# A change to a kernel

A Trainium2 kernel in raw Bass. Each change is traced through the code before it is run; then its result is given, and at the end why.

## The inputs

From the reference program:

~~~python
D_MODEL = 1024
BATCH = 1
SEQ = 256
DEPTH = 2
N_A_LAYERS = DEPTH // 2
N_B_LAYERS = DEPTH - N_A_LAYERS
N_DENSE = (DEPTH + 1) // 2
N_MOE = DEPTH // 2
RMS_EPS = 1e-6
A_HEADS = 4
A_INNER = D_MODEL
A_HEAD_DIM = A_INNER // A_HEADS
A_CONV = 4
A_CHUNK = 64
B_HEADS = 16
B_HEAD_DIM = D_MODEL // B_HEADS
B_KV_GROUPS = 4
B_REP = B_HEADS // B_KV_GROUPS
CMP_LEN = 32
CMP_STRIDE = 16
CMP_HIDDEN = 256
SEL_BLOCK = 64
SEL_TOPN = 16
WINDOW = 512
NSA_Q_BLOCK = 32
FORCED_SCORE = 1e4
FFN_DENSE = 2816
N_EXPERTS = 8
TOP_K = 2
FFN_EXPERT = 3584
FFN_TOKEN_BLOCK = 128
kernel_name = "yoco_mlstm_nsa_moe_block"
_drawn_inputs = setup_inputs
def setup_inputs(seed: int = 0) -> dict:
    key = jax.random.key(seed)
    ks = jax.random.split(key, 24)
    f32 = jnp.float32
    def nrm(k, shape, s):
        return jax.random.normal(k, shape, f32) * s
    D = D_MODEL
    HD = B_HEADS * B_HEAD_DIM
    GD = B_KV_GROUPS * B_HEAD_DIM
    i_bias = nrm(ks[4], (N_A_LAYERS, A_HEADS), 0.1)
    f_bias = jnp.linspace(3.0, 6.0, A_HEADS, dtype=f32)[None, :] + nrm(ks[5], (N_A_LAYERS, A_HEADS), 0.1)
    return {
        "x": nrm(ks[0], (BATCH, SEQ, D), 1.0),
        "norm_mix": 1.0 + nrm(ks[1], (DEPTH, D), 0.02),
        "norm_ffn": 1.0 + nrm(ks[2], (DEPTH, D), 0.02),
        "a_w_in": nrm(ks[3], (N_A_LAYERS, D, 4 * A_INNER + 2 * A_HEADS), D ** -0.5),
        "a_b_gate": jnp.concatenate([i_bias, f_bias], axis=-1),
        "a_conv": nrm(ks[6], (N_A_LAYERS, A_CONV, 2 * A_INNER), A_CONV ** -0.5),
        "a_norm_h": 1.0 + nrm(ks[7], (N_A_LAYERS, A_INNER), 0.02),
        "a_w_out": nrm(ks[8], (N_A_LAYERS, A_INNER, D), A_INNER ** -0.5),
        "norm_kv": 1.0 + nrm(ks[9], (D,), 0.02),
        "b_w_kv": nrm(ks[10], (D, 6 * GD), D ** -0.5),
        "b_cmp_pos": nrm(ks[11], (CMP_LEN, 2, B_HEAD_DIM), 0.02),
        "b_cmp_w1": nrm(ks[12], (2, CMP_LEN * B_HEAD_DIM, CMP_HIDDEN), (CMP_LEN * B_HEAD_DIM) ** -0.5),
        "b_cmp_w2": nrm(ks[13], (2, CMP_HIDDEN, B_HEAD_DIM), CMP_HIDDEN ** -0.5),
        "b_w_q": nrm(ks[14], (N_B_LAYERS, D, HD + 3 * B_HEADS), D ** -0.5),
        "b_b_gate": nrm(ks[15], (N_B_LAYERS, 3 * B_HEADS), 0.02),
        "b_w_out": nrm(ks[16], (N_B_LAYERS, HD, D), HD ** -0.5),
        "f_w_gu": nrm(ks[17], (N_DENSE, D, 2 * FFN_DENSE), D ** -0.5),
        "f_w_down": nrm(ks[18], (N_DENSE, FFN_DENSE, D), FFN_DENSE ** -0.5),
        "m_router": nrm(ks[19], (N_MOE, D, N_EXPERTS), D ** -0.5),
        "m_w_gu": nrm(ks[20], (N_MOE, N_EXPERTS, D, 2 * FFN_EXPERT), D ** -0.5),
        "m_w_down": nrm(ks[21], (N_MOE, N_EXPERTS, FFN_EXPERT, D), FFN_EXPERT ** -0.5),
        "norm_final": 1.0 + nrm(ks[22], (D,), 0.02),
    }
def setup_inputs(seed=0):
    import zlib
    import numpy as np
    out = dict(_drawn_inputs(seed))
    spreads = {}
    factors = {'norm_kv': 2.724, 'b_cmp_pos': 3.321, 'b_b_gate': 5.025, 'norm_final': 2.824}
    for name, (base, spread) in spreads.items():
        noise = np.random.default_rng([zlib.crc32(name.encode()), seed]).standard_normal(out[name].shape)
        drawn = base * np.exp(spread * noise) if base else spread * noise
        out[name] = __import__('jax').numpy.asarray(drawn.astype(out[name].dtype))
    for name, factor in factors.items():
        out[name] = (out[name] * factor).astype(out[name].dtype)
    return out
~~~

## The kernel

This version passes the check below. Parts that the changes do not touch are left out, as marked.

~~~python
import concourse.bass as bass
from concourse import mybir
from contextlib import ExitStack
P = 128
D, T = 1024, 256
NT, KD = T // P, D // P
HA, DA = 4, 256
HB, DB, G, R = 16, 64, 4, 4
NC_, CL, CS = 15, 32, 16
CH = 256
FD, NE, FE = 2816, 8, 3584
EPS = 1e-6
NEG = -1e30
ORDER = [(t, g) for half in (0, 2) for t in (1, 0) for g in (half, half + 1)]
FIRST_T = ORDER[0][0]
SLOT = 2048
RAW, EXTRA, SPLIT = 8, 3, 4
RING = RAW + EXTRA
UP_SLOTS, DOWN_SLOTS = 28, 14
JOB_SLOTS = UP_SLOTS + DOWN_SLOTS
PAIRS, PAIRS_MAX = NE // 2, NE // 2 + 4
CAP_B = 64
COLS = 2 * PAIRS_MAX + 2
# ... lines 24 to 29 stand in the diff
C_CONV = C_GAIN + 56
C_BIF = C_CONV + 64
C_BG = C_BIF + 2
C_POS = C_BG + 48
C_W2 = C_POS + 32
C_WS = C_W2 + 256
WS = 72
C_END = C_WS + KD * WS
def trunk(nc, x, packed, wts, moe, norm_ffn1, norm_final, out):
    F32, FR, I32 = mybir.dt.float32, mybir.dt.float32r, mybir.dt.int32
    ALU, ACT, AX = mybir.AluOpType, mybir.ActivationFunctionType, mybir.AxisListType
    ctx = ExitStack()
    ctx.enter_context(nc.allow_non_contiguous_dma("weights"))
    edge = [(nc.sbuf_base + 31) // 32 * 32]
    def sb(name, shape, dt=F32, at=None):
        size = 4
        for n in shape[1:]:
            size *= n
        if at is None:
            at = edge[0]
            edge[0] = (at + size + 31) // 32 * 32
        return nc.alloc_sbuf_tensor_at(name, list(shape), dt, offset=at), at
    raw, raw_at = sb("raw", [P, RAW, SLOT])
    w_hi, _ = sb("w_hi", [P, SPLIT, SLOT], FR)
    w_lo, _ = sb("w_lo", [P, RAW, SLOT], FR, raw_at)
    xs, _ = sb("xs", [P, NT, D])
    xn, xn_at = sb("xn", [P, NT, D])
    ht_hi, ht_at = sb("ht_hi", [P, KD, T], FR)
    ht_lo, _ = sb("ht_lo", [P, KD, T], FR)
    at_hi, a0 = sb("at_hi", [P, 22 * T], FR)
    at_lo, _ = sb("at_lo", [P, 22 * T], FR)
    arena_end = edge[0]
# ... lines 62 to 141 left out
    B = [ctx.enter_context(nc.psum_tensor(f"bank{i}", [P, 512], F32)) for i in range(8)]
# ... lines 143 to 165 left out
    s_g, s_silu, s_u, s_mul = sem("gate_half"), sem("silu_done"), sem("up_half"), sem("act_done")
    s_tp, s_tph, s_tpl = sem("act_transposed"), sem("at_hi_ready"), sem("at_lo_ready")
    s_kva, s_kvd = sem("kv_copied_act"), sem("kv_copied_dve")
    s_xf, s_xch = sem("blocks_ready"), sem("blocks_hi")
    s_hid, s_hidt, s_hidc = sem("hidden_ready"), sem("hidden_transposed"), sem("hidden_t_copied")
    s_w2, s_kc = sem("compressed"), sem("compressed_copied")
    s_qc = sem("q_copied")
    s_ng, s_ngb, s_nge = sem("nsa_gates"), sem("nsa_gates_biased"), sem("nsa_gates_exp")
    s_cs, s_cb, s_ce, s_cp = sem("cmp_scores"), sem("cmp_biased"), sem("cmp_exp"), sem("cmp_probs")
    s_ct, s_ctc = sem("cmp_transposed"), sem("cmp_t_copied")
    s_as, s_ab, s_ae = sem("att_scores"), sem("att_biased"), sem("att_exp")
    s_cf, s_sca, s_scd = sem("coefficients_ready"), sem("att_scaled_act"), sem("att_scaled_dve")
    s_at, s_atc, s_av = sem("att_transposed"), sem("att_t_copied"), sem("att_out")
    s_aoh, s_aol = sem("att_out_hi"), sem("att_out_lo")
    s_hgx = sem("gained")
    s_lg, s_le, s_lex = sem("logits"), sem("logits_shifted"), sem("logits_exp")
    s_lgt, s_lgc = sem("logits_turned"), sem("logits_copied")
    s_selm, s_rank, s_tab = sem("chosen"), sem("ranked"), sem("jobs_ready")
    s_sel, s_gs, s_sgc = sem("one_hot"), sem("places"), sem("places_copied")
    s_ga, s_gr, s_gt = sem("gathered"), sem("gathered_copied"), sem("gathered_transposed")
    s_gah, s_gal = sem("gathered_hi"), sem("gathered_lo")
    s_gc, s_gates = sem("place_gates_copied"), sem("token_gates_ready")
    s_gab, s_grb, s_gtb, s_gb = sem("b_gathered"), sem("b_gathered_copied"), sem("b_gathered_transposed"), sem("b_rows_ready")
    s_bsilu, s_bact = sem("b_silu_done"), sem("b_act_done")
    s_bt, s_bat = sem("b_act_transposed"), sem("b_at_ready")
    s_yh, s_yl, s_yb, s_scat, s_fin = sem("y_hi_ready"), sem("y_lo_ready"), sem("b_y_ready"), sem("scattered"), sem("final_ready")
    QK0, V0, O0, WO0 = 0, 8, 12, 16
    FF0, DN0, KV0, W10, VV0, BO0, N0 = 20, 42, 53, 59, 65, 67, 71
    Q_SLOT = (57, 58, 63, 64)
    def job_slot(e, s):
        return moe[e, s, :, :].rearrange("e p n -> p (e n)")
    def splits_before(n):
# ... lines 198 to 205 stand in the diff
        r = max((n - N0 - UP_SLOTS) // (2 * JOB_SLOTS), 0)
        return splits_before(n) + r * (-JOB_SLOTS % SPLIT)
    def hi_free(n):
        p = n - 1
        while not is_split(p) or hi_order(p) > hi_order(n) - SPLIT:
            p -= 1
        return p + 1
    def hi_freed(i, n):
        if isinstance(i, int):
            return hi_free(n + i * (2 * JOB_SLOTS))
        return i * (2 * JOB_SLOTS) + (hi_free(n + 4 * JOB_SLOTS) - 4 * JOB_SLOTS)
    TURNS = [n % RAW for n in range(N0 - RAW, N0 - 4)] + [RAW, RAW + 1] + [n % RAW for n in range(N0 - 4, N0)] + [RAW + 2]
    EXTRA_FREE = (VV0 + 2, VV0 + 2, N0)
    ROUND = 2 * JOB_SLOTS
    def buffer(n):
        if n < N0:
            return n % RAW
        r = max((n - N0 - UP_SLOTS) // ROUND, 0)
        return TURNS[(n - N0 + r * (-ROUND % RING)) % RING]
    N_TABLE = N0 + UP_SLOTS + 5 * ROUND
    load_count, load_after, last_in = [], [], {}
    for n in range(N_TABLE):
        b = buffer(n)
        before = last_in.get(b)
        load_after.append(before + 1 if before is not None else EXTRA_FREE[b - RAW] if b >= RAW else 0)
        load_count.append(16 if before is None else load_count[before] + 16)
        last_in[b] = n
    def landing(i, n):
        if isinstance(i, int):
            return load_count[n + i * ROUND]
        step = load_count[n + 3 * ROUND] - load_count[n + 2 * ROUND]
        return i * step + (load_count[n + 2 * ROUND] - 2 * step)
    def freed(i, n):
        if isinstance(i, int):
            return load_after[n + i * ROUND]
        return i * ROUND + (load_after[n + 2 * ROUND] - 2 * ROUND)
    def slot_raw(n):
        b = buffer(n)
        return raw[:, b, :] if b < RAW else more[b - RAW][:, :]
    def slot_lo(n):
        b = buffer(n)
        return w_lo[:, b, :] if b < RAW else more_lo[b - RAW][:, :]
    def weights(buf, n, b):
        at = w_hi[:, hi_order(n) % SPLIT, :] if buf is w_hi else slot_raw(n) if buf is raw else slot_lo(n)
        return at.rearrange("p (a b) -> p a b", b=b)
    def head(n):
        t, g = ORDER[n // R]
        return t, R * g + n % R
    def cmp_tile(i):
        return FIRST_T if i == 0 else 1 - FIRST_T
    def conv_bank(s, b):
        return B[s % 3][:, b * 256:b * 256 + 256] if s else B[6 + b][:, 0:256]
    def num_banks(h):
        return (B[4], B[5]) if h == HA - 1 else (B[6], B[7])
    def tile_ready(engine, sem_, c, t, n):
        if t == 0:
            engine.wait_ge(sem_, c + 1)
# ... lines 263 to 273 stand in the diff
    @block.sync
    def _(sp):
        def load(n, src, i=0):
            if n >= RAW:
                sp.wait_ge(s_used, freed(i, n))
            sp.dma_start(slot_raw(n), src).then_inc(landed[buffer(n)], 16)
        sp.dma_start(xs[:, 0, :], x[0, 0:P, :]).then_inc(s_x[0], 16)
        sp.dma_start(xs[:, 1, :], x[0, P:T, :]).then_inc(s_x[1], 16)
        for n in range(N0):
            load(n, wts[n, :, :])
            if n == 0:
                sp.dma_start(pk[:], packed).then_inc(s_pk, 16)
        for s in range(UP_SLOTS):
            load(N0 + s, job_slot(slice(0, 1), s))
        sp.wait_ge(s_tab, 1)
# ... lines 289 to 301 stand in the diff
            e_b = expert(i * 2 + 2)
            phase_loads(i, N0 + UP_SLOTS, e_b, expert(i * 2 + 1))
            phase_loads(i, N0 + UP_SLOTS + JOB_SLOTS, expert(i * 2 + 3), e_b)
        for i in range(PAIRS - 2):
            round_loads(i)
        with sp.Fori(PAIRS - 2, rounds) as i:
            round_loads(i)
        e_b = expert(rounds * 2 + 2)
        phase_loads(rounds, N0 + UP_SLOTS, e_b, expert(rounds * 2 + 1))
        phase_loads(rounds, N0 + UP_SLOTS + JOB_SLOTS, None, e_b)
        sp.wait_ge(s_used, rounds * (2 * JOB_SLOTS) + (N0 + UP_SLOTS + JOB_SLOTS))
        sp.dma_start(gfb[:], norm_final.partition_broadcast(P).rearrange("p a d -> p (a d)")).then_inc(s_gfb, 16)
        for n in range(4):
            t, half = divmod(n, 2)
            w = slice(half * 512, half * 512 + 512)
            sp.wait_ge(s_fin, n + 1)
            sp.dma_start(out[0, t * P:(t + 1) * P, w], xn[:, t, w]).then_inc(s_out, 16)
        sp.wait_ge(s_out, 16 * 4)
    @block.gpsimd
    def _(pool):
        n = [0]
        g = nc.gpsimd
        def step(ins):
            n[0] += 1
            ins.then_inc(s_pc, 1)
            pool.wait_ge(s_pc, n[0])
        step(g.memset(ident[:], 0.0))
        step(g.affine_select(out=ident[:], in_=ident[:], compare_op=ALU.not_equal, fill=1.0, base=0,
                             pattern=[[-1, P]], channel_multiplier=1))
        step(g.memset(consts[:, 0:1], -0.5))
        step(g.memset(consts[:, 1:2], 1.0))
# ... lines 333 to 400 left out
    def _(act):
# ... lines 402 to 458 left out
        for s in range(8):
            split_to(s + AHEAD)
# ... lines 461 to 469 left out
        split_to(V0 + AHEAD)
# ... lines 471 to 475 left out
        for c in range(2):
            split_to(V0 + 2 * c + 1 + AHEAD)
# ... lines 478 to 496 left out
        for h in range(HA):
            if h == 3:
                head_out(3)
            split_to(O0 + h + AHEAD)
# ... lines 501 to 504 left out
        split_to(WO0 + AHEAD - 1)
# ... lines 506 to 521 left out
        for c in range(6):
            n = FF0 + 4 * c
            width = 512 if c < 5 else 256
            split_to(n + (1 if c < 5 else 0) + AHEAD)
# ... lines 526 to 533 left out
            split_to(n + (3 if c < 5 else 1) + AHEAD)
        dense_high(5)
        split_to(KV0 - 1 + AHEAD)
# ... lines 537 to 539 left out
        for i in range(4):
            split_to(KV0 + i + AHEAD)
# ... lines 542 to 554 left out
        def q_copied(i):
            split_to(Q_SLOT[i] + AHEAD)
# ... lines 557 to 561 left out
        for c in range(2):
            split_to(W10 + 2 * c + 1 + AHEAD)
# ... lines 564 to 613 left out
        for n in range(2 * HB):
            first = sc[:, n % SC, 0:P * (head(n)[0] + 1)]
            act.wait_ge(s_cf, n + 1)
            a(first, first, ACT.Copy, scale=coef[:, 0, n:n + 1]).then_inc(s_sca, 1)
# ... lines 618 to 652 left out
        def gathered_rows(h, bank, a_job):
            act.wait_ge(s_ga, a_job * 2 + (h + 1))
            a(rows_g[:, h * 512:(h + 1) * 512], bank[:, :], ACT.Copy).then_inc(s_gr, 1)
        def gathered_high(h, bank, a_job):
            act.wait_ge(s_gt, a_job * 2 + (h + 1))
            a(ht_hi[:, 2 * h:2 * h + 2, :].rearrange("p k (o t) -> p (k o) t", o=2),
              bank[:, :].rearrange("p (k t) -> p k t", k=4), ACT.Copy).then_inc(s_gah, 1)
# ... lines 660 to 670 left out
        for h in range(2):
            gathered_rows(h, B[h], 0)
        for h in range(2):
            gathered_high(h, B[4 + h], 0)
        places_copied(0, 0)
        def phase(i, first, up, up_plus, down, gather, gather_job):
            paired = up is not None and down is not None
            length = (UP_SLOTS if up is not None else 0) + (DOWN_SLOTS if down is not None else 0)
            nxt = [TURN]
            def split(m):
                while nxt[0] <= min(m, length - 1 + (TURN if gather is not None else 0)):
                    n = first + nxt[0]
                    if is_split(n):
                        act.wait_ge(landed[buffer(n)], landing(i, n))
                        act.wait_ge(s_used, hi_freed(i, n))
                        a(w_hi[:, hi_order(n) % SPLIT, :], slot_raw(n), ACT.Copy).then_inc(s_hi, 1)
                    nxt[0] += 1
            def used(m):
                act.wait_ge(s_used, i * (2 * JOB_SLOTS) + (first + m + 1))
            def high_a(c, plus):
                act.wait_ge(s_tp, (i + plus) * 7 + (11 + c + 1))
                a(at_hi[:, 4 * c * P:(4 * c + 4) * P], B[4 + c % 2][:, :], ACT.Copy).then_inc(s_tph, 1)
            def silu_b(c):
                if c >= 2:
                    act.wait_ge(s_bact, i * 7 + (c - 1))
                a(sgb[:, c % 2, :], B[0][:, 0:256], ACT.Silu).then_inc(s_bsilu, 1)
            def turned_b(c):
                act.wait_ge(s_bt, i * 7 + (c + 1))
                src = B[4 + c % 2][:, 0:256].rearrange("p (b o t) -> p o b t", b=2, o=2)
                a(at_b[:, 4 * c:4 * c + 4, :].rearrange("p (o b) t -> p o b t", o=2), src, ACT.Copy).then_inc(s_bat, 1)
            for m in range(DOWN_SLOTS):
                c, h = divmod(m, 2)
                if up is None:
                    if m == 0:
# ... lines 705 to 731 stand in the diff
                    if up == 0 and m == gather + 3:
# ... lines 733 to 744 stand in the diff
                    for h in range(2):
                        if h == 0:
                            act.wait_ge(s_y, i + (9 + 1))
                        else:
                            used(length - 1)
                        a(y_hi[:, h * 512:(h + 1) * 512], B[2 + h][:, :], ACT.Copy, scale=gcol[:, 0:1]).then_inc(s_yh, 1)
                else:
                    used(length - 1)
                    a(y_b[:], B[0 if up is None else 2][:, :], ACT.Copy, scale=gcol[:, 1:2]).then_inc(s_yb, 1)
            if up is not None:
                split(length - 1 + TURN)
        phase(0, N0, 0, 0, None, 3, 1)
        act.wait_ge(s_tab, 1)
        rounds = act.value_load(tab[0:1, 0:1], min_val=PAIRS - 1, max_val=PAIRS_MAX - 1)
        def both_phases(i):
            phase(i, N0 + UP_SLOTS, 1, 0, 0, 3, i * 2 + 2)
            phase(i, N0 + UP_SLOTS + JOB_SLOTS, 0, 1, 1, 3, i * 2 + 3)
        for i in range(PAIRS - 2):
            both_phases(i)
        with act.Fori(PAIRS - 2, rounds) as i:
            both_phases(i)
        phase(rounds, N0 + UP_SLOTS, 1, 0, 0, None, None)
        phase(rounds, N0 + UP_SLOTS + JOB_SLOTS, None, 0, 1, None, None)
        for n in range(4):
            t, half = divmod(n, 2)
            w = slice(half * 512, half * 512 + 512)
            act.wait_ge(s_xu, rounds * 8 + (17 + n))
            a(junk[:, t, w], xs[:, t, w], ACT.Square, scale=D ** -0.5,
              accum_out=stats[:, 56 + 2 * t + half:57 + 2 * t + half]).then_inc(s_sq, 1)
    @block.vector
    def _(dve):
# ... lines 776 to 818 left out
        def residual(stage, banks, last_slot, parts=range(4)):
            for n in parts:
                b = banks[n]
                t, half = divmod(n, 2)
# ... lines 823 to 830 left out
        first = slice(0, SLOT // 2), slice(SLOT // 2, SLOT)
        v.tensor_tensor(w_lo[:, 0, first[0]], raw[:, 0, first[0]], w_hi[:, 0, first[0]].bitcast(F32), ALU.subtract).then_inc(s_half0, 1)
        ht_low(0, 0, pairs=(0, 1))
        v.tensor_tensor(w_lo[:, 0, first[1]], raw[:, 0, first[1]], w_hi[:, 0, first[1]].bitcast(F32), ALU.subtract).then_inc(s_lo, 1)
# ... lines 835 to 854 left out
        for s in range(8):
            split_to(s + AHEAD)
# ... lines 857 to 875 left out
        split_to(V0 + AHEAD - 1)
# ... lines 877 to 881 left out
        split_to(O0 + AHEAD - 1)
# ... lines 883 to 900 left out
        for h in range(HA):
            if h + 1 < HA:
                weighted(h + 1)
            if h < 3:
                split_to(O0 + h + AHEAD)
# ... lines 906 to 936 left out
        for c in range(6):
            n = FF0 + 4 * c
            width = 512 if c < 5 else 256
            split_to(n + (1 if c < 5 else 0) + AHEAD)
            if c:
                dense_low(c - 1)
            split_to(n + (3 if c < 5 else 1) + AHEAD)
# ... lines 944 to 951 left out
        split_to(KV0 - 2 + AHEAD)
# ... lines 953 to 956 left out
        def token_blocks():
            for c in range(2):
# ... lines 959 to 961 left out
                for g in range(G):
                    src = ct[:, c, g, :]
                    blocks = bass.AP(src.tensor, src.offset, [list(src.ap[0]), [2, 16], [CS, NC_]])
# ... lines 965 to 972 left out
        for i in range(4):
            split_to(KV0 + i + AHEAD)
# ... lines 975 to 986 left out
        split_to(Q_SLOT[2] + AHEAD)
# ... lines 988 to 1033 left out
        def head_scale(n):
# ... lines 1035 to 1041 left out
            last = sc[:, n % SC, lk:2 * lk]
            v.tensor_scalar(last, last, coef[:, 1, n:n + 1], None, ALU.mult).then_inc(s_scd, 1)
# ... lines 1044 to 1131 left out
        def ids(first, n):
            return iot[:, first:first + n].rearrange("p (k o) -> p k o", o=1).broadcast_to([P, n, NE])
        def spread(table, src, first, n, cols):
            pick = picks[:, first:first + n, :].rearrange("p (o k) e -> p o k e", o=1).broadcast_to([P, NT, n, NE])
# ... lines 1136 to 1139 left out
        def job_tables(part):
# ... lines 1141 to 1149 left out
            elif part == 1:
# ... lines 1151 to 1154 left out
            elif part == 2:
                step(v.tensor_tensor(above, above, tie, ALU.add))
                step(v.tensor_reduce(order, above, AX.X, ALU.add))
            elif part == 3:
# ... lines 1159 to 1163 left out
            elif part == 4:
# ... lines 1165 to 1168 left out
            elif part == 5:
                step(v.tensor_tensor(over, cnt, cap, ALU.is_gt))
                step(v.tensor_tensor_scan(rank, ones[:, 0:NE], over, 0.0, ALU.mult, ALU.add))
            elif part == 6:
# ... lines 1173 to 1176 left out
            elif part == 7:
# ... lines 1178 to 1186 left out
            elif part == 8:
# ... lines 1188 to 1190 left out
            elif part == 9:
                spread(gatej, r[9], 1, NE - 1, early)
            elif part == 10:
# ... lines 1194 to 1199 left out
        def gathered_low(h, bank, n):
            dve.wait_ge(s_gah, n * 2 + (h + 1))
            v.tensor_tensor(ht_lo[:, 2 * h:2 * h + 2, :].rearrange("p k t -> p (k t)"), bank[:, :],
                            ht_hi[:, 2 * h:2 * h + 2, :].rearrange("p k t -> p (k t)").bitcast(F32),
                            ALU.subtract).then_inc(s_gal, 1)
        for part in range(6):
            job_tables(part)
        for h in range(2):
            gathered_low(h, B[4 + h], 0)
        split_to(N0 - 1 + TURN)
        def phase(i, first, up, up_plus, down, gather, gather_job):
            paired = up is not None and down is not None
            length = (UP_SLOTS if up is not None else 0) + (DOWN_SLOTS if down is not None else 0)
            nxt = [TURN]
            def split(m):
                while nxt[0] <= min(m, length - 1 + (TURN if gather is not None else 0)):
                    n = first + nxt[0]
                    if is_split(n):
                        dve.wait_ge(s_hi, i * JOB_SLOTS + (splits_before(n) + 1))
                        v.tensor_tensor(slot_lo(n), slot_raw(n), w_hi[:, hi_order(n) % SPLIT, :].bitcast(F32),
                                        ALU.subtract).then_inc(s_lo, 1)
                    nxt[0] += 1
            def low_a(c, plus):
                dve.wait_ge(s_tph, (i + plus) * 7 + (11 + c + 1))
                dst = slice(4 * c * P, (4 * c + 4) * P)
                v.tensor_tensor(at_lo[:, dst], B[4 + c % 2][:, :], at_hi[:, dst].bitcast(F32), ALU.subtract).then_inc(s_tpl, 1)
            def product_a(c):
                dve.wait_ge(s_used, i * (2 * JOB_SLOTS) + (first + up_slot(c, 1, 1, paired) + 1))
                dve.wait_ge(s_silu, (i + up_plus) * 7 + (12 + c + 1))
                dve.wait_ge(s_tp, (i + up_plus) * 7 + (11 + c))
                v.tensor_tensor(av[:, 0, :], sg[:, 0, :], B[1][:, :], ALU.mult).then_inc(s_mul, 1)
            def product_b(c):
                dve.wait_ge(s_used, i * (2 * JOB_SLOTS) + (first + up_slot(c, 1, 1, paired) + 1))
                dve.wait_ge(s_bsilu, i * 7 + (c + 1))
                if c >= 2:
                    dve.wait_ge(s_bt, i * 7 + (c - 1))
                v.tensor_tensor(avb[:, c % 2, :], sgb[:, c % 2, :], B[1][:, 0:256], ALU.mult).then_inc(s_bact, 1)
            for m in range(DOWN_SLOTS):
                c, h = divmod(m, 2)
# ... lines 1239 to 1257 stand in the diff
                    job_tables(7 + 2 * m)
                if gather is not None:
                    if m == gather:
# ... lines 1261 to 1270 stand in the diff
                    for h in range(2):
                        dve.wait_ge(s_yh, i * 2 + (h + 1))
                        v.scalar_tensor_tensor(y_lo[:, h * 512:(h + 1) * 512], B[2 + h][:, :], gcol[:, 0:1],
                                               y_hi[:, h * 512:(h + 1) * 512].bitcast(F32), ALU.mult, ALU.subtract).then_inc(s_yl, 1)
                    split(length - 1 + TURN)
                for n, bank in enumerate(scatter_banks(gather is None)):
                    t, half = divmod(n, 2)
                    dve.wait_ge(s_scat, i * 8 + (4 * down + n + 1))
                    dve.wait_ge(s_xu, i * 8 + (4 * down + 9 + n))
                    xv = xs[:, t, half * 512:(half + 1) * 512]
                    v.tensor_tensor(xv, xv, B[bank][:, :], ALU.add).then_inc(s_xu, 1)
                    if up is not None:
                        split(length - 1 + min(AHEAD + n, TURN))
            if up is not None:
                split(length - 1 + TURN)
        phase(0, N0, 0, 0, None, 3, 1)
        dve.wait_ge(s_tab, 1)
        rounds = dve.value_load(tab[0:1, 0:1], min_val=PAIRS - 1, max_val=PAIRS_MAX - 1)
        def both_phases(i):
            phase(i, N0 + UP_SLOTS, 1, 0, 0, 3, i * 2 + 2)
            phase(i, N0 + UP_SLOTS + JOB_SLOTS, 0, 1, 1, 3, i * 2 + 3)
        for i in range(PAIRS - 2):
            both_phases(i)
        with dve.Fori(PAIRS - 2, rounds) as i:
            both_phases(i)
        phase(rounds, N0 + UP_SLOTS, 1, 0, 0, None, None)
        phase(rounds, N0 + UP_SLOTS + JOB_SLOTS, None, 0, 1, None, None)
        dve.wait_ge(s_gfb, 16)
        for t in range(NT):
            inv = stats[:, 18 + t:19 + t]
            dve.wait_ge(s_rstd, 4 * NT + t + 1)
# ... lines 1302 to 1305 left out
    def _(pe):
        mm = nc.tensor.matmul
        def mm3(out_, sh, sl, mh, ml, first, last):
            mm(out_, sh, mh, start=first, stop=False)
            mm(out_, sh, ml, start=False, stop=False)
            return mm(out_, sl, mh, start=False, stop=last)
        def wait_slot(n, i=None):
            pe.wait_ge(s_lo, (n if i is None else i * JOB_SLOTS + n) + 1)
# ... lines 1314 to 1344 left out
        def features(n, bank, fresh=None, hi=ht_hi, lo=ht_lo):
# ... lines 1346 to 1354 left out
        def wide(n, b, banks, kt0, nkt, first, last, sem_, hi=hth, lo=htl, fresh=None):
            wait_slot(n)
            for t in range(NT):
                for k in range(nkt):
                    if t == 0:
                        fresh_k(fresh, kt0 + k)
                    ins = mm3(B[banks[t]][:, 0:b], hi(kt0 + k, t), lo(kt0 + k, t), weights(w_hi, n, b)[:, k, :],
                              weights(w_lo, n, b)[:, k, :], first and k == 0, last and k == nkt - 1)
                if last and t == 0:
                    ins.then_inc(sem_, 1)
            ins.then_inc(s_used, 1)
        def down(n, banks, kt0, first, last, hi=hth, lo=htl, fresh=None):
            wait_slot(n)
            fresh_k(fresh, kt0, 2)
            for t in range(NT):
                for half in range(2):
                    for k in range(2):
                        w = slice(half * 512, half * 512 + 512)
                        ins = mm3(B[banks[2 * t + half]][:, :], hi(kt0 + k, t), lo(kt0 + k, t),
                                  weights(w_hi, n, 1024)[:, k, w], weights(w_lo, n, 1024)[:, k, w],
                                  first and k == 0, last and k == 1)
                    if last and 2 * t + half < 3:
                        ins.then_inc(s_y, 1)
            ins.then_inc(s_used, 1)
        def down_two(n, banks, kt0, first, last, turns, fresh=None):
            for t in range(NT):
                for half in range(2):
                    for s in range(2):
# ... lines 1383 to 1387 left out
                        for k in range(2):
                            kt = kt0 + 2 * s + k
                            ins = mm3(B[banks[2 * t + half]][:, :], hth(kt, t), htl(kt, t),
                                      weights(w_hi, n + s, 1024)[:, k, w], weights(w_lo, n + s, 1024)[:, k, w],
                                      first and s == 0 and k == 0, last and s == 1 and k == 1)
                        if t == 1 and half == 1:
                            ins.then_inc(s_used, 1)
                        elif last and s == 1:
# ... lines 1396 to 1398 left out
        def small_features(bank, fresh=None):
# ... lines 1400 to 1453 left out
        def numerator(h):
# ... lines 1455 to 1458 left out
            elif h < 3:
# ... lines 1460 to 1468 left out
        for h in range(HA):
            if h == 2:
                pe.wait_ge(s_vc, 4)
            c, half = divmod(h, 2)
# ... lines 1473 to 1483 left out
        def first_gates():
            for t in range(NT):
                for half in range(2):
# ... lines 1487 to 1494 left out
                    elif half == 1:
# ... lines 1496 to 1509 left out
        for c in range(6):
# ... lines 1511 to 1515 left out
            elif c < 5:
# ... lines 1517 to 1534 left out
        for k in range(11):
            pe.wait_ge(s_tpl, min(k + 1, 11))
            down(DN0 + k, (0, 1, 2, 3), 2 * k, k == 0, k == 10, ath, atl)
# ... lines 1538 to 1621 left out
        def group_part(grp, j):
# ... lines 1623 to 1630 left out
            if j < 2 * (t + 1):
                b, k = divmod(j, t + 1)
# ... lines 1633 to 1662 left out
        for k in range(2):
            heads_ready(k)
            down(BO0 + k, (0, 1, 2, 7), 2 * k, k == 0, False)
# ... lines 1666 to 1693 left out
        def gather(h, bank, job, first=False):
            pe.wait_ge(s_sel, job * 2 + 2)
            for t in range(NT):
                if first:
# ... lines 1698 to 1707 left out
        def places(job):
            for t in range(NT):
                mm(B[6][:, 2 * P:2 * P + 1], sel_oh[:, t, :], gatej[:, t, column(job)], start=t == 0, stop=t == 1)
            for t in range(NT):
                ins = nc.tensor.transpose(B[6][:, t * P:(t + 1) * P], sel_oh[:, t, :], ident[:])
            ins.then_inc(s_gs, 1)
# ... lines 1714 to 1718 left out
        def gather_bt(bank, b_job):
            pe.wait_ge(s_grb, b_job + 1)
            for k in range(4):
                ins = nc.tensor.transpose(bank[:, k * P:(k + 1) * P], rows_b[:, k * P:(k + 1) * P], ident[:])
            ins.then_inc(s_gtb, 1)
        def wait_split(i, n):
            pe.wait_ge(s_lo, i * JOB_SLOTS + (splits_before(n) + 1))
        def wait_raw(i, n):
            pe.wait_ge(landed[buffer(n)], landing(i, n))
        def gu(i, n, s, bank, kind):
            half = s % 2
            if kind == 0:
                wait_split(i, n)
                for k in range(4):
                    kk = 4 * half + k
                    block = slice((kk % 2) * P, (kk % 2) * P + P)
                    ins = mm3(bank[:, :], ht_hi[:, kk // 2, block], ht_lo[:, kk // 2, block], weights(w_hi, n, 512)[:, k, :],
                              weights(w_lo, n, 512)[:, k, :], kk == 0, kk == 7)
            else:
                wait_raw(i, n)
                for k in range(4):
                    kk = 4 * half + k
                    for side in range(2):
                        ins = mm(bank[64 * side:64 * side + 64, 0:256], xb[:, kk, :],
                                 weights(raw, n, 512)[:, k, 256 * side:256 * side + 256], start=kk == 0, stop=kk == 7)
            ins.then_inc(s_used, 1)
        def down_part(i, n, d, kind, to=2):
            if kind == 0:
                wait_split(i, n)
                pe.wait_ge(s_tpl, i * 7 + (11 + d // 2 + 1))
                for half in range(2):
                    for k in range(2):
                        kk = 2 * d + k
                        block, w = slice(kk * P, (kk + 1) * P), slice(half * 512, half * 512 + 512)
                        ins = mm3(B[to + half][:, :], at_hi[:, block], at_lo[:, block], weights(w_hi, n, 1024)[:, k, w],
                                  weights(w_lo, n, 1024)[:, k, w], d == 0 and k == 0, d == 13 and k == 1)
                    if d == 13 and half == 0:
                        ins.then_inc(s_y, 1)
            else:
                wait_raw(i, n)
                pe.wait_ge(s_bat, i * 7 + (d // 2 + 1))
                for k in range(2):
                    for side in range(2):
                        ins = mm(B[to][64 * side:64 * side + 64, :], at_b[:, 2 * d + k, :],
                                 weights(raw, n, 1024)[:, k, 512 * side:512 * side + 512],
                                 start=d == 0 and k == 0, stop=d == 13 and k == 1)
            ins.then_inc(s_used, 1)
        for h in range(2):
            gather(h, B[h], 0, True)
        for h in range(2):
            gather_t(h, B[4 + h], 0)
        pe.wait_ge(s_gates, 1)
        places(0)
        pe.wait_ge(s_gal, 1)
        gu(0, N0, 0, B[0], 0)
        pe.wait_ge(s_gal, 2)
        gu(0, N0 + 1, 1, B[0], 0)
        def phase(i, first, up, up_plus, down, gather_at, gather_job, following):
            paired = up is not None and down is not None
            length = (UP_SLOTS if up is not None else 0) + (DOWN_SLOTS if down is not None else 0)
            def turned(c, plus):
                pe.wait_ge(s_mul, (i + plus) * 7 + (12 + c + 1))
                if c >= 2:
                    pe.wait_ge(s_tpl, (i + plus) * 7 + (11 + c - 1))
                elif down == 1:
                    pe.wait_ge(s_bat, i * 7 + 7)
                for j in range(4):
                    ins = nc.tensor.transpose(B[4 + c % 2][:, j * P:(j + 1) * P], av[:, 0, j * P:(j + 1) * P], ident[:])
                ins.then_inc(s_tp, 1)
            def turned_b(c):
                pe.wait_ge(s_bact, i * 7 + (c + 1))
                if c >= 2:
                    pe.wait_ge(s_bat, i * 7 + (c - 1))
                else:
                    pe.wait_ge(s_tpl, i * 7 + (11 + 7))
# ... lines 1794 to 1841 stand in the diff
                pe.wait_ge(s_bsilu, i * 7 + 7)
                for d in range(2):
                    down_part(i, first + length + down_slot(d, False), d, 1, 0)
            elif following is not None:
                if up == 0:
                    pe.wait_ge(s_gb, i + (up_plus + 1))
                    pe.wait_ge(s_silu, (i + up_plus) * 7 + (12 + 7))
                else:
                    pe.wait_ge(s_gal, (i + 1) * 2 + 2)
                    pe.wait_ge(s_bsilu, i * 7 + 7)
                for u in range(2):
                    gu(i, first + length + u, u, B[0], following)
            if down is None:
                return
            if up == 0:
                pe.wait_ge(s_mul, (i + up_plus) * 7 + (12 + 7))
                pe.wait_ge(s_tpl, (i + up_plus) * 7 + (11 + 6))
            elif up == 1:
                pe.wait_ge(s_bact, i * 7 + 7)
                pe.wait_ge(s_bat, i * 7 + 6)
            if up is None:
                pe.wait_ge(s_xu, i * 8 + 16)
            if paired:
                pe.wait_ge(s_sgc, i * 2 + (down + 2))
            if down == 1:
                pe.wait_ge(s_yb, i + 1)
            for n, b in enumerate(scatter_banks(gather_at is None)):
                t, half = divmod(n, 2)
                if down == 0:
                    pe.wait_ge(s_yl, i * 2 + (half + 1))
                    sel = selt[:, 0, t * P:(t + 1) * P]
# ... lines 1873 to 1880 left out
        def both_phases(i):
            phase(i, N0 + UP_SLOTS, 1, 0, 0, 3, i * 2 + 2, 0)
            phase(i, N0 + UP_SLOTS + JOB_SLOTS, 0, 1, 1, 3, i * 2 + 3, 1)
# ... lines 1884 to 1887 left out
        phase(rounds, N0 + UP_SLOTS, 1, 0, 0, None, None, "last")
        phase(rounds, N0 + UP_SLOTS + JOB_SLOTS, None, 0, 1, None, None, None)
    ctx.close()
def kernel(**inputs):
# ... lines 1892 to 1918 left out
    def gated(gu, dn, width):
        out = []
        for c in range(width // 512):
            out += [gu[:, k:k + 4, base + c * 512:base + (c + 1) * 512] for base in (0, width) for k in (0, 4)]
        if width % 512:
            out += [gu[:, :, base + width - 256:base + width] for base in (0, width)]
# ... lines 1925 to 1941 left out
    moe = np.empty((NE, JOB_SLOTS, P, SLOT), np.float32)
# ... lines 1943 to 1954 left out
~~~

## The check

Each version is built for the chip and then run in the instruction-level simulator with its race detector on. The run must end, and the outputs must be finite and agree with the reference within bounds. A version can fail by a data race, a semaphore race, a deadlock, NaN or inf, wrong values, a read of memory that it has not written, or a refusal by the build. The simulator fills memory that was never written with NaN and refuses most reads of bytes that still belong to an earlier tile.

## Change 1, to the kernel above

~~~diff
--- before.py
+++ after.py
@@ -24,6 +24,7 @@
 XW = 2 * 16 * G * NC_ + 12
 XM = G * NC_ + 12
 AHEAD = 3
+MOE_AHEAD = 5
 SC = 4
 TURN = 4
 C_GAIN = 0
@@ -198,8 +199,8 @@
         r, m = divmod(n - N0 - UP_SLOTS, 2 * JOB_SLOTS)
         if r < 0:
             return n
-        d = max(m - JOB_SLOTS, 0)
-        return N0 + UP_SLOTS + r * JOB_SLOTS + min(m, JOB_SLOTS) // 3 + 2 * (d // 3) + d % 3
+        b, d = min(m, JOB_SLOTS), max(m - JOB_SLOTS, 0)
+        return N0 + UP_SLOTS + r * JOB_SLOTS + 2 * (b // 6) + max(b % 6 - 4, 0) + 4 * (d // 6) + min(d % 6, 4)
     def is_split(n):
         return splits_before(n + 1) > splits_before(n)
     def hi_order(n):
@@ -263,11 +264,11 @@
         else:
             engine.wait_ge(s_used, n + 1)
     def up_slot(c, h, u, paired):
-        return (3 if paired else 2) * (2 * c + h) + u
+        return (6 if paired else 4) * c + 2 * h + u
     def column(job):
         return slice(job, job + 1) if isinstance(job, int) else bass.ds(job, 1)
     def down_slot(d, paired):
-        return 3 * d + 2 if paired else d
+        return 6 * (d // 2) + 4 + d % 2 if paired else d
     def scatter_banks(late):
         return (6, 7, 5, 2) if late else (6, 7, 1, 5)
     block = ctx.enter_context(nc.Block())
@@ -289,13 +290,14 @@
         rounds = sp.value_load(tab[0:1, 0:1], min_val=PAIRS - 1, max_val=PAIRS_MAX - 1)
         def phase_loads(i, first, up, down):
             n = first
-            for d in range(DOWN_SLOTS):
+            for c in range(DOWN_SLOTS // 2):
                 if up is not None:
-                    for u in range(2):
-                        load(n, job_slot(bass.ds(up, 1), 2 * d + u), i)
+                    for u in range(4):
+                        load(n, job_slot(bass.ds(up, 1), 4 * c + u), i)
                         n += 1
-                load(n, job_slot(bass.ds(down, 1), UP_SLOTS + d), i)
-                n += 1
+                for d in (2 * c, 2 * c + 1):
+                    load(n, job_slot(bass.ds(down, 1), UP_SLOTS + d), i)
+                    n += 1
         def expert(col):
             return sp.value_load(tab[0:1, column(col)], min_val=0, max_val=NE - 1)
         def round_loads(i):
@@ -705,27 +707,23 @@
                         turned_b(6)
                     continue
                 last = up_slot(c, h, 1, paired)
+                split(min(last + MOE_AHEAD, length + 1))
                 if up == 0 and h == 0:
-                    split(last + AHEAD)
                     used(last)
                     act.wait_ge(s_mul, (i + up_plus) * 7 + (12 + c))
                     a(sg[:, 0, :], B[0][:, :], ACT.Silu).then_inc(s_silu, 1)
                     if c:
                         high_a(c - 1, up_plus)
                 elif up == 0:
-                    split(last + AHEAD)
                     if c == 0 and down == 1:
                         turned_b(6)
                 elif h == 0:
-                    split(last + AHEAD)
-                    if c == 0:
-                        high_a(6, 0)
                     used(last)
                     silu_b(c)
-                    if c:
-                        turned_b(c - 1)
+                elif c:
+                    turned_b(c - 1)
                 else:
-                    split(last + AHEAD)
+                    high_a(6, 0)
                 if m == 3 and down is not None:
                     places_copied(i * 2 + (down + 1), up)
                 if gather is not None:
@@ -733,12 +731,10 @@
                         rows_b_copied(B[7], i + up_plus)
                     if up == 0 and m == gather + 5:
                         gathered_b(B[7], i + up_plus)
-                    if up == 1 and m in (gather + 3, gather + 4):
-                        gathered_rows(m - gather - 3, B[7], i + 1)
-                    if up == 1 and m in (gather + 5, gather + 7):
-                        gathered_high((m - gather - 5) // 2, B[7], i + 1)
-            if up is not None:
-                split(length - 1 + AHEAD)
+                    if up == 1 and m in (gather + 3, gather + 5):
+                        gathered_rows((m - gather - 3) // 2, B[7], i + 1)
+                    if up == 1 and m in (gather + 7, gather + 9):
+                        gathered_high((m - gather - 7) // 2, B[7], i + 1)
             if down is not None:
                 act.wait_ge(s_gc, i * 2 + (down + 1))
                 if down == 0:
@@ -1239,19 +1235,15 @@
                 if up is None:
                     continue
                 last = up_slot(c, h, 1, paired)
+                split(min(last + MOE_AHEAD, length + 1))
                 if up == 0 and h == 0:
-                    split(last + AHEAD)
                     if c:
                         low_a(c - 1, up_plus)
                 elif up == 0:
-                    split(last + AHEAD)
                     product_a(c)
-                elif h == 0:
-                    split(last + AHEAD)
+                elif h == 1:
                     if c == 0:
                         low_a(6, 0)
-                else:
-                    split(last + AHEAD)
                     product_b(c)
                 if down is None and m < 3:
                     job_tables(6 + 2 * m)
@@ -1261,10 +1253,8 @@
                         if down is not None:
                             dve.wait_ge(s_gs, i * 2 + (down + 2))
                         one_hot(column(gather_job), P if up else CAP_B)
-                    if m in (gather + 5, gather + 7) and up == 1:
-                        gathered_low((m - gather - 5) // 2, B[7], i + 1)
-            if up is not None:
-                split(length - 1 + AHEAD)
+                    if m in (gather + 7, gather + 9) and up == 1:
+                        gathered_low((m - gather - 7) // 2, B[7], i + 1)
             if down is not None:
                 if down == 0:
                     dve.wait_ge(s_gc, i * 2 + 1)
@@ -1794,48 +1784,55 @@
                 for b in range(2):
                     ins = nc.tensor.transpose(B[4 + c % 2][:, b * P:(b + 1) * P], avb[:, c % 2, b * P:(b + 1) * P], ident[:])
                 ins.then_inc(s_bt, 1)
-            for m in range(DOWN_SLOTS):
-                c, h = divmod(m, 2)
-                if up is not None:
-                    if m == 1 and down is not None:
+            for c in range(DOWN_SLOTS // 2):
+                if up is None:
+                    if c == 0:
+                        turned_b(6)
+                    else:
+                        for d in (2 * c, 2 * c + 1):
+                            down_part(i, first + d, d, 1, 0)
+                    continue
+                for h in range(2):
+                    if c == 0 and h == 1 and down is not None:
                         pe.wait_ge(s_xu, i * 8 + (4 * down + 11))
-                    if m == 2 and down is not None:
+                    if c == 1 and h == 0 and down is not None:
                         pe.wait_ge(s_xu, i * 8 + (4 * down + 12))
                     if c and up == 0:
                         pe.wait_ge(s_mul if h else s_silu, (i + up_plus) * 7 + (12 + c))
                     elif c:
                         pe.wait_ge(s_bact if h else s_bsilu, i * 7 + c)
-                    for u in range(2):
-                        if m:
-                            gu(i, first + up_slot(c, h, u, paired), 2 * m + u, B[h], up)
-                    if h == 0 and c and up == 0:
+                    if c or h:
+                        for u in range(2):
+                            gu(i, first + up_slot(c, h, u, paired), 2 * h + u, B[h], up)
+                    if c and h == 0 and up == 0:
                         turned(c - 1, up_plus)
-                    if m == 0 and up == 1:
+                    if c == 0 and h == 0 and up == 1:
                         turned(6, 0)
-                    if h == 0 and c and up == 1:
-                        turned_b(c - 1)
-                if m == 0 and down == 1:
+                    if c == 1 and h == 0 and up == 0 and paired:
+                        places(i * 2 + (down + 1))
+                if up == 0 and c == 0 and paired:
                     turned_b(6)
-                if up is None and m >= 2:
-                    down_part(i, first + down_slot(m, paired), m, down, 0)
-                elif paired:
-                    down_part(i, first + down_slot(m, paired), m, down)
-                if m == 2 and paired:
+                if up == 0 and gather_at is not None and c == 3:
+                    gather_bt(B[7], i + up_plus)
+                if up == 1 and c:
+                    turned_b(c - 1)
+                if up == 1 and c == 1:
                     places(i * 2 + (down + 1))
+                if paired:
+                    for d in (2 * c, 2 * c + 1):
+                        down_part(i, first + down_slot(d, paired), d, down)
                 if gather_at is not None:
-                    if up == 0 and m == gather_at + 2:
+                    if up == 0 and c == 2:
                         gather_b(B[7], gather_job)
-                    if up == 0 and m == gather_at + 4:
-                        gather_bt(B[7], i + up_plus)
-                    if up == 1 and m == gather_at + 2:
+                    if up == 1 and c == 2:
                         gather(0, B[7], gather_job)
-                    if up == 1 and m == gather_at + 3:
+                    if up == 1 and c == 3:
                         pe.wait_ge(s_gr, i * 2 + 3)
                         gather(1, B[7], gather_job)
-                    if up == 1 and m == gather_at + 4:
+                    if up == 1 and c == 4:
                         pe.wait_ge(s_gr, i * 2 + 4)
                         gather_t(0, B[7], i + 1)
-                    if up == 1 and m == gather_at + 6:
+                    if up == 1 and c == 5:
                         pe.wait_ge(s_gal, i * 2 + 3)
                         gather_t(1, B[7], i + 1)
             if following == "last":
~~~

### Trace

1. Hunks in order.
- `MOE_AHEAD = 5` added.
- `splits_before` re-counted: 6-slot groups instead of 3, feeding `is_split`, `hi_order` and `hi_free`.
- `up_slot` and `down_slot`: a paired group is 4 up slots, then 2 down slots.
- `phase_loads`: same regrouping on SP.
- ACT loop: one early `split(min(last + MOE_AHEAD, length + 1))`; `turned_b` moves to h = 1; `high_a(6, 0)` moves to m = 1; gathered rows at m = 6, 8 and gathered high at m = 10, 12.
- DVE loop: same split, `low_a(6, 0)` at m = 1, `gathered_low` at m = 10, 12.
- PE loop: per c, both `gu` pairs, then transposes, then two `down_part`; `places`, `gather*` re-placed (B4 to B7).

2. Do the split counts match the slots? First paired phase has down A split at m%6 = 4, 5. `2 * (b // 6) + max(b % 6 - 4, 0)` gives 0 at b = 4, 1 at 5, 2 at 6, 14 at 42. Second phase splits d%6 = 0..3: 4 at d = 4, still 4 at 6, 28 at 42. The sum 42 equals the per-round `JOB_SLOTS`. Agrees.

3. Do SP, PE and layout agree? SP group c loads job slots 4c..4c+3, then down 2c, 2c+1. PE uses `6*c + 2*h + u` and `6 * (d // 2) + 4 + d % 2`: c = 0 gives 0..5, c = 3 gives 18..23, c = 6 gives 36..41. `gu` looks only at `s % 2`, so 2h+u serves. The pre-issued slots 0, 1 are skipped by `if c or h`. Unpaired phase 0 gives 4c+2h+u, unchanged. `s_used` therefore still counts in slot order.

4. Can the longer look-ahead deadlock phase 0? There every slot is split and slot n needs n-4 used.
- ACT at (c,0) splits to 4c+6, needing 4c+2 used before silu(c). PE reaches 4c+2 in `gu(c,1)`, which waits for product(c-1), not silu(c). For c = 0 it has no multiply wait, and slots 0..3 were split by `split_to(N0 - 1 + TURN)`.
- ACT at (c,1) splits to 4c+8, needing 4c+4 used. That is `gu(c+1,0)`, waiting silu(c), already issued at (c,0).
- DVE holds product(c) behind that split. `gu(c+1,0)` precedes `turned(c)` on PE, so product(c) is not needed for it.
- c = 2: gather_b stands before slot 12, and ACT m = 5 needs 12. Its `s_sel` comes from DVE m = 3, which needs only slot 8 and slot 7. c = 3: gather_bt needs the ACT copy at m = 6, whose split to 18 needs slot 14, before gather_bt. ACT m = 7 needs slot 16, after it. No cycle. Last trip: slots 28 and up that fall in the window are raw, so no early wait on `s_tab` loads.

5. Paired up == 0: (c,0) splits to 6c+6, whose w_hi place frees at 6c; (c,1) to 6c+8, freeing at 6c+2, inside `gu(c,1)`. Both PE points precede what ACT and DVE then produce. c = 1: slot 9 frees at 3, slot 12 at 6, and slot 6 needs silu(0), issued at m = 0. c = 6 caps at 43, and next slots 0, 1 are raw.

6. Paired up == 1: slots 4, 5 split at m = 0, 10, 11 at m = 2, 16, 17 at m = 4 after 4, 5 are used by down c = 0. Slots 34, 35 split at m = 10 after 22, 23. Slot 42 frees at 34, 43 at 35, both in down c = 5, before `gu(6,0)`. PE needs 42, 43 for `following`; the removed `split(length - 1 + AHEAD)` only adds 44, which the final TURN split covers after y is copied.

7. Round boundary: `-JOB_SLOTS % SPLIT` is 2, so next slots 4, 5 free at old 38, 39; 10, 11 at 39. The ring of 11 skips 4 there (84+4 = 88), so a load of slot k up to 6 needs slot k-7 used. Slots 4, 5 need 39, 40 of the old phase. All passed by m = 0.

8. Moved transposes. PE `turned(6, 0)` still issues at c = 0, h = 0 in B4. ACT now does silu_b(0), needing only slot 1, then `high_a(6, 0)`; DVE `low_a(6, 0)` follows at m = 1, before product_b(0). `turned_b(0)` into B4 waits `s_tpl` 18. Down c = 0 waits 12. PE `turned_b(c-1)` waits `s_bact` c, from product_b(c-1) of the previous group, and ACT copies it at (c,1). product_b(c) waits `s_bt` c-1, met in group c-1. The avb and sgb halves are each protected by these waits.
For up == 0, turned_b(6) follows both `gu` pairs of c = 0; ACT copies at m = 1 after split to 8, needing slot 2. `turned(0)` waits `s_bat` 7, protecting B4 and B5.

9. Does the shifted `places` collide in B6 or break sel_oh? PE waits `s_xu` +12 before `gu(1,0)`, so scatter banks 6, 7, 1, 5 are drained. `places` follows in both kinds. DVE one_hot at m = 3 waits `s_gs`. ACT at m = 3 does turned_b(0) before `places_copied`, matching PE's turned_b(0) then `places`. The inner waits of `places_copied` are left out.

10. B7 chain, up == 1: gather(0) after c = 2, rows 0 at m = 6; gather(1) after c = 3 waits `s_gr` i*2+3, rows 1 at m = 8 (index 1); gather_t(0) after c = 4 waits i*2+4, high and low at m = 10; gather_t(1) after c = 5 waits `s_gal` i*2+3, read at m = 12. ACT m = 10 needs slot 31 used, `gu(5,0)`, before gather_t(1). `following` waits `s_gal` (i+1)*2+2 before scatter touches B7. For up == 0, gather_b, the ACT copy at m = 6, gather_bt, the ACT copy at m = 8 and the `s_gb` wait chain likewise.

11. Tail: "last" issues d = 0, 1 at first+length+d into B0; the final phase does turned_b(6) at c = 0 and d = 2..13 afterwards, as slots 2..13. No double issue. Splits cap at `length - 1` when gather is None, so raw down slots are never split. `hi_freed` for a symbolic i shifts by two full rounds, where the pattern is periodic.

12. Engine order: ACT and DVE are strict FIFO and PE matmuls complete in program order, as the Trainium skill's TensorE page states; the used-count arguments rest on that. Operands keep their old shapes and memories, and SBUF does not grow.

13. Weighing: no failure was found. The riskiest point is the deeper split before product and silu in phase 0, closed by `gu(c+1,0)` waiting on silu(c) and not product(c), and by `gu(c,1)` waiting on product(c-1) and not silu(c); next is w_hi reuse, closed by `act.wait_ge(s_used, hi_freed(i, n))`. Remaining risk lies in lines left out. The forecast is a pass.

Verdict before the run: it passes the check (chance of passing: 88 in 100).

### Result

The version passed the check. It also gave the right result on a Trainium2 chip.

## Why change 1 passed

A near version failed with a data race:

~~~text
PsumBankConflict: PSUM bank conflict (core 0): PE WRITE(bank1) and the earlier DVE READ(bank1) both use PSUM bank 1, partitions 0-31, and nothing orders them: the earlier instruction is DVE instruction #607 and engine PE is only synchronized with DVE instructions through #605.
Prior Instruction I-6093 : DVE TensorTensor wait:S[act_transposed]>=17 out=[dt.float32@av_59_set:[[1024, 128], [1, 512]]] in=[dt.float32@sg_58_set:[[1024, 128], [1, 512]], dt.float32@bank1_set:[[512, 128], [1, 512]]] op=AluOpType.mult  update:S[act_done]++1
[cut]
~~~

From that version to this one:

~~~diff
--- before.py
+++ after.py
@@ -1807,4 +1807,6 @@
                     if c and h == 0 and up == 0:
                         turned(c - 1, up_plus)
+                    if c == 0 and h == 0 and up == 1:
+                        turned(6, 0)
                     if c == 1 and h == 0 and up == 0 and paired:
                         places(i * 2 + (down + 1))
@@ -1813,6 +1815,4 @@
                 if up == 0 and gather_at is not None and c == 3:
                     gather_bt(B[7], i + up_plus)
-                if up == 1 and c == 0:
-                    turned(6, 0)
                 if up == 1 and c:
                     turned_b(c - 1)
~~~

The easiest place to break was bank 1 at the entry to the first paired phase. `product_a(6)` of phase 0 reads `B[1]` on DVE, and PE then overwrites that bank in `gu` with c = 0, h = 1.

- `if c and up == 0` and `elif c` give no wait at c = 0.
- `pe.wait_ge(s_xu, i * 8 + (4 * down + 11))` asks for 11 when i = 0, likely met before phase 0.
- This `gu` is raw, so its `wait_raw` orders only the load.
- Phase 0 leaves at `if down is None: return`, before the later `s_mul` wait.

What remains is `turned(6, 0)`, whose `s_mul` wait is for 0 + 12 + 6 + 1 = 19, the end of that product. Here it is issued in the h = 0 trip, ahead of the h = 1 `gu`.

The near version issued it after both trips. Its message shows the pair: the DVE multiply waiting `act_transposed` >= 17 (11 + 6, so c = 6 with i = 0), reading `bank1`, against a PE write, with PE synchronized only through #605 and the read at #607. The message does not print the PE instruction; the h = 1 `gu` is likely.

The deciding rule is the skill's PSUM page: two engines on one bank and quadrant must be ordered. The message applies it.

The trace in hindsight. The forecast was right. Step 8 came nearest: it placed `turned(6, 0)` at c = 0, h = 0, but weighed it only for B4 and never asked what protects bank 1 from the h = 1 `gu`. Step 13 ranked the phase 0 look-ahead and w_hi reuse highest, so the order that the near version breaks was left unclosed. Step 1 is wrong in one detail: it puts the transposes after both `gu` pairs, but `turned(c - 1, up_plus)` and `turned(6, 0)` stand in the h = 0 trip, between the two pairs; for `turned(6, 0)` the order that step 1 gives is the near version's. Step 9 rested partly on the left-out body of `places_copied`. The pass settles that doubt for this input in the simulator, and the chip gave the right result in its run; the look-ahead counts of steps 4 to 7 also held.

To carry over. When a PE loop is regrouped, check for each moved transpose which later bank write relied on its semaphore wait, not only the bank it writes itself; test the first trip, where the loop's own waits are skipped and counts from earlier rounds may already be met.
